# A change to a kernel

A Trainium2 kernel in raw Bass. Each change is traced through the code before it is run; then its result is given, and at the end why.

## The inputs

From the reference program:

~~~python
D_MODEL = 2048
BATCH = 1
SEQ = 256
DEPTH = 2
CTX_LEN = 256
GRID_W = 64
Q_BLOCK = 128
ROPE_THETA = 10000.0
EPS = 1e-6
GQA_HEADS = 8
GQA_KV_HEADS = 2
GQA_GROUP = GQA_HEADS // GQA_KV_HEADS
GQA_HEAD_DIM = 128
GQA_WIDTH = GQA_HEADS * GQA_HEAD_DIM
MLA_HEADS = 8
MLA_NOPE_DIM = 128
MLA_ROPE_DIM = 64
MLA_QK_DIM = MLA_NOPE_DIM + MLA_ROPE_DIM
MLA_V_DIM = 128
MLA_Q_RANK = 512
MLA_KV_RANK = 512
MLA_WIDTH = MLA_HEADS * MLA_V_DIM
D_MIX = GQA_WIDTH + MLA_WIDTH
IN_SIZES = (GQA_WIDTH, GQA_KV_HEADS * GQA_HEAD_DIM, GQA_KV_HEADS * GQA_HEAD_DIM, GQA_WIDTH,
            MLA_Q_RANK, MLA_KV_RANK, MLA_ROPE_DIM, MLA_WIDTH)
D_IN = GQA_WIDTH + 2 * GQA_KV_HEADS * GQA_HEAD_DIM + GQA_WIDTH + MLA_Q_RANK + MLA_KV_RANK + MLA_ROPE_DIM + MLA_WIDTH
D_POOL = D_MODEL // 2
D_ATTN = D_MODEL // 2
D_MIX_2 = D_POOL + D_ATTN
POOL_WINDOWS = (2, 4, 8, 16)
N_POOL_GROUPS = len(POOL_WINDOWS)
POOL_GROUP = D_POOL // N_POOL_GROUPS
DIFF_HEAD_DIM = 64
ROPE_BASE = 10000.0
def setup_inputs(seed=0):
    out = dict(first_inputs(seed))
    for name, value in second_inputs(seed + 1).items():
        if name != "x":
            out[name + "_2"] = value
    return out
def setup_inputs(seed=0):
    import zlib
    import numpy as np
    out = dict(_drawn_inputs(seed))
    spreads = {}
    factors = {'ctx': 3.554,
     'b_ada': 8.0,
     'norm_g': 8.0,
     'q_gain': 8.0,
     'k_gain': 8.0,
     'cq_gain': 8.0,
     'ckv_gain': 8.0,
     'w_uq': 3.374,
     'norm_w_2': 3.827,
     'pool_scale_2': 5.988,
     'q_norm_w_2': 8.0,
     'k_norm_w_2': 8.0,
     'lambda_q1_2': 3.451,
     'lambda_k1_2': 8.0,
     'lambda_k2_2': 7.483,
     'subln_w_2': 35.187}
    for name, (base, spread) in spreads.items():
        noise = np.random.default_rng([zlib.crc32(name.encode()), seed]).standard_normal(out[name].shape)
        drawn = base * np.exp(spread * noise) if base else spread * noise
        out[name] = __import__('jax').numpy.asarray(drawn.astype(out[name].dtype))
    for name, factor in factors.items():
        out[name] = (out[name] * factor).astype(out[name].dtype)
    return out
~~~

## The kernel

This version passes the check below. Parts that the changes do not touch are left out, as marked.

~~~python
from contextlib import ExitStack
import numpy as np
import concourse.bass as bass
from concourse import mybir
P = 128
D = 2048
KC = D // P
S = 256
T = 2 * S
HEADS = 8
HD = 128
KV_HEADS = 2
GQA_GROUP = HEADS // KV_HEADS
RANK = 512
RC = RANK // P
LAYERS = 4
EPS = 1e-6
GRID_W = 64
WINDOWS = (2, 4, 8, 16)
PAD = 8
SLOT = 1024
RAW = 4
SPL = 2
KS = 4
GF = 256
ADA_UNIT = 2048
ADA_ROWS = 3 * D // P
ADA_BLOCKS = 3 * D // 512
ADA_FIRST = 8
ADA_RING = 6
OPEN_UNITS = 4 * ADA_FIRST
ADA_SPANS = ((1, 1), (1, 2), (2, 0), (2, 1), (2, 2), (3, 1), (3, 2))
ADA_QUADS = ADA_FIRST + 4 * len(ADA_SPANS)
MOD_SPANS = ((0, 2), (1, 0), (3, 0))
MOD_COLS = 1024
MOD_BLOCKS = tuple((layer, part, half) for layer, part in MOD_SPANS for half in range(2))
MOD_TILES = MOD_COLS // P
ADA_ORDER = (0, 4, 1, 5, 2, 6, 3, 7, 8, 9, 10, 11)
F32 = mybir.dt.float32
F32R = mybir.dt.float32r
ALU = mybir.AluOpType
ACT = mybir.ActivationFunctionType
AX = mybir.AxisListType
BY_QUARTER = tuple((j, s) for s in range(4) for j in range(2))
PAIRED = ((0, 0), (1, 0), (0, 1), (1, 1), (0, 2), (0, 3), (1, 2), (1, 3))
IN_TURN = tuple((j, s) for j in range(2) for s in range(4))
LAT = slice(S, T)
ALL = slice(0, T)
def lam_init(layer):
    return 0.8 - 0.6 * float(np.exp(-0.3 * layer))
def plan_phases():
# ... lines 52 to 54 left out
    def add(kind, **kw):
        ph = dict(kind=kind, at=dict(at), **kw)
        phases.append(ph)
        return ph
    def linear(name, layer, pairs, toks, mode, evac, dst, ada=0, sync=False, heads=None, att=None, sub=None,
# ... lines 60 to 74 left out
        if sub:
            at["sub"] += HEADS
    def attention(layer, comps, scale, slots, both, wide=False):
        spans = [(q0 + qt * P, nk) for q0, nk in ([(S, T), (0, S)] if both else [(S, T)]) for qt in range(S // P)]
        if wide:
            steps = [(2 * pair + e, q0, nk) for pair in range(HEADS // 2) for q0, nk in spans for e in range(2)]
        else:
            steps = [(h, q0, nk) for h in range(HEADS) for q0, nk in spans]
        a = dict(steps=steps, comps=comps, scale=scale, at0=at["att"], qk0=at["qk"], layer=layer, wide=wide)
        assert wide or len(steps) + 1 <= slots
        at["att"] += len(steps)
        at["qk"] += len(steps) * comps
        return a
    def all_stages(groups):
        return {4 * g + s: (kind, j, s) for g, (kind, j) in groups.items() for s in range(4)}
# ... lines 90 to 94 left out
    for layer in range(LAYERS):
        both = layer % 2 == 0
        toks = ALL if both else LAT
        if layer > 0:
            add("root", layer=layer)
            add("apply", layer=layer, name="ada")
            at["apply"] += KC
        q_heads = {7: ("q", 0, 0), 8: ("q", 1, 0), 9: ("q", 0, 1), 11: ("q", 1, 1), 12: ("q", 2, 0), 14: ("q", 2, 1)}
        if layer < 2:
# ... lines 104 to 119 left out
            def count_ranks():
                at["step"] += RC
                at["ms"] += RC
                at["root"] += 1
                at["apply"] += RC
            count_ranks()
# ... lines 126 to 163 left out
def squares(name, group):
    return name in ("q", "k") or (name == "kv" and group == 0)
def build(nc, dram, out):
    PH = plan_phases()
    SLOTS = PH[-1]["end"]["slot"]
    ctx = ExitStack()
    with ctx:
        cursor = [(nc.sbuf_base + 31) // 32 * 32]
        def place(name, shape, dt=F32, at=None):
            words = int(np.prod(shape[1:]))
            if at is None:
                at = cursor[0]
                cursor[0] += (words * 4 + 31) // 32 * 32
                assert cursor[0] <= nc.sbuf_usable_end, (name, cursor[0])
            return nc.alloc_sbuf_tensor_at(name, shape, dt, offset=at)
# ... lines 179 to 195 left out
        Q = place("mix_a", [P, HEADS, T])
        G = place("mix_b", [P, HEADS, T])
# ... lines 198 to 214 left out
        PERM_HEADS = (consts[:, 3, :], consts[:, 5, :])
        PERM_MLA = consts[:, 4, :]
# ... lines 217 to 223 left out
        lam = place("lambda", [P, 8])
        stat = place("softmax_stats", [P, 8, 4])
        eps_col = place("eps", [P, 1])
        x_ms = place("x_mean_square", [P, 8])
        x_rs = place("x_root", [P, 8])
        q_ms = place("q_mean_square", [P, 64])
        q_rs = place("q_root", [P, 64])
        lamv = pool_s[:, :, :].rearrange("p b n -> p (b n)")[:, 0:512].rearrange("p (a b d) -> p a b d", a=4, b=2)
        M = ctx.enter_context(nc.psum_tensor("products", [P, 4, 512], F32))
        SC = ctx.enter_context(nc.psum_tensor("scores", [P, 2, 512], F32))
        B = ctx.enter_context(nc.psum_tensor("turned", [P, 512], F32))
        AD = ctx.enter_context(nc.psum_tensor("modulation", [P, 512], F32))
        def sem(name):
            return ctx.enter_context(nc.semaphore(name))
# ... lines 238 to 253 left out
        x_tile, x_tile_sq, x_gained, x_gain_sum = sem("x_tile"), sem("x_tile_sq"), sem("x_gained"), sem("x_gain_sum")
        x_sums, x_var, x_rooted = sem("x_sums"), sem("x_var"), sem("x_rooted")
        x_inverse, x_spread, x_final = sem("x_inverse"), sem("x_spread"), sem("x_final")
        sums_done, k_rooted, k_normed = sem("sums_done"), sem("k_rooted"), sem("k_normed")
# ... lines 258 to 271 left out
        N_CONST = 16 * 4
        N_TABLES = 16 * 4
        X_IN = {0: 64, 1: 160, 2: 192, 3: 208}
        KR_CHUNK = 12
        ADA_AFTER = (1, 1, 5, 5)
        ADA_COLUMN = 6
        HANDED = ("start", "attn", "ysplit")
        def handed_over(pi, eng):
            ph = PH[pi]
            if pi > 0 and (ph["kind"] in HANDED or ph.get("sync")):
                for s in ends.values():
                    eng.wait_ge(s, pi)
        def rounds(ph, body):
            for i in range(ph["pairs"]):
                body(i)
        def columns_ready(layer, parts):
            if layer == 0 and parts == 2:
                return ada_ready, ADA_FIRST
            if (layer, parts - 1) in ADA_SPANS:
                return ada_ready, ADA_FIRST + ADA_SPANS.index((layer, parts - 1)) + 1
            return mod_ready, 2 * MOD_SPANS.index((layer, parts - 1)) + 2
        def span_of(quad):
            return (quad - ADA_FIRST) // 4, (quad - ADA_FIRST) % 4
        FREE = []
# ... lines 296 to 306 left out
        SWAPS, SWAP_DMAS = {}, [0]
        HEAD_AT, KNORMS, GROUP_FREED, HEADS_DONE, KROOTS_DONE, FD_AT = {}, [0], [], {}, {}, {}
# ... lines 309 to 335 left out
        def rank_places(ph):
            name = ph["ranks"]
            if name == "cq":
                toks = ph["toks"]
                return toks, craw[:, 0:RC, toks], cqh[:, :, toks], c_low[:, 0:RC, toks], 2, 2, 3, SC[:, 0, :]
            return ALL, craw[:, RC:2 * RC, :], ckh[:, :, :], c_low[:, RC:2 * RC, :], 0, 4, 5, SC[:, 1, :]
        XS = (0, 1, 3, 4)
        def xs(t):
            return tmp[:, XS[t % 4], :]
        x_acc = tmp[:, 0, :]
        def square_place(t):
            return x_acc if t == 0 else tmp[:, 1 + (t - 1) % 4, :]
        gained = pool_s[:, :, 0:S]
        swapped = pool_s[:, :, 0:S]
        def opens(ph, i):
            return ph["at"]["slot"] == 0 and i == 0
        def quad_bank(b):
            return (AD, B)[b % 2]
        def unit_place(u):
            if u < OPEN_UNITS:
                r = u % ADA_RING
                place = ada_w[:, r - 4, :] if r >= 4 else \
                    (Q, G)[r // 2][:, 4 * (r % 2):4 * (r % 2) + 4, :].rearrange("p t n -> p (t n)")
                return place, ada_landed[r], u // ADA_RING + 1
            return ada_w[:, u % 2, :], ada_landed[4 + u % 2], OPEN_UNITS // ADA_RING + (u - OPEN_UNITS) // 2 + 1
        PIECES, BLOCK_END, UNITS_DONE, BLOCKS_DONE = {}, {}, {}, {}
# ... lines 362 to 374 left out
        BLOCKS_BY_UNITS = {4 * q + 4: ph["at"]["mod"] // KC for ph in PH if ph.get("ada")
                           for q in range(ph["at"]["ada"], ph["at"]["ada"] + ph["ada"])}
        OUT_FIRST = {ph["at"]["mod"] // KC: ph["at"]["slot"] for ph in PH
                     if ph.get("name") == "out" and ph["layer"] == 0}
        def split_beside(pi, t, split):
            beside = {5: {3: 1, 5: 2, 7: 3, 10: 4, 13: 5}, 3: {3: 1, 7: 2, 11: 3}}[PH[pi + 1]["ahead"]]
            if t in beside:
                split(PH[pi + 1]["at"]["slot"] + beside[t])
        def slot_plan(ph, i):
            if opens(ph, i):
                return BY_QUARTER
            return PAIRED if ph["ahead"] and i == 0 else IN_TURN
        def group_end(ph, i, j):
            return max(k for k, (g, _) in enumerate(slot_plan(ph, i)) if g == j) + 1
        def evac_slot(ph, i):
            return group_end(ph, i, 0)
        def q_columns(a, comps, layer):
            v = a[:, 0:32 * comps].rearrange("p (h t c) -> p h t c", t=4, c=comps)
            return v if layer % 2 == 0 else v[:, :, 2:4, :]
        def att_step(ph, slot):
            if not ph.get("att"):
                return None
            s = slot - ph["att"]["first"]
            return s if s <= len(ph["att"]["steps"]) else None
        def scale_col(a, h, q0, e):
            return (h * 4 + q0 // P) * a["comps"] + e
# ... lines 401 to 403 left out
            def slot(n):
                if n >= RAW:
                    sp.wait_ge(slot_used, n - RAW + 1)
                sp.dma_start(raw[:, n % RAW, :], ws[n, :, :]).then_inc(raw_landed[n % RAW], 16)
                if n in SWAPS:
                    swap(*SWAPS[n])
                for p in PIECES.get(n - 1, ()):
                    piece(p)
            def piece(p):
                if p >= 2:
                    sp.wait_ge(mod_used, p - 1)
                if p < 2 or UNITS_DONE[p] > UNITS_DONE[p - 2]:
                    sp.wait_ge(ada_used, UNITS_DONE[p])
                sp.dma_start(mod_w[:, p % 2, :], dram["mod_slots"][p, :, :]).then_inc(mod_landed[p % 2], 16)
            def swap(layer, kind, j, e):
                sp.wait_ge(freed_dve, GROUP_FREED[e])
                if kind == "k":
                    sp.wait_ge(k_normed, KNORMS[e] + 1)
                if e > 0:
                    sp.wait_ge(roped, e)
                buf = {"q": (Q, G), "k": (kb, k2)}[kind][layer // 2]
                half = 64 if layer < 2 else 16
                for p in range(0, P, half):
                    sp.dma_start(swapped[p:p + half, :, :], buf[p ^ half:(p ^ half) + half, 2 * j:2 * j + 2, LAT]
                                 ).then_inc(perm_done, 16)
            def unit(u):
                place, landed, _ = unit_place(u)
                if BLOCKS_DONE.get(u, 0) > 0:
                    sp.wait_ge(mod_col, BLOCKS_DONE[u])
                used = u + 1 - (ADA_RING if u < OPEN_UNITS else 2)
                if used > 0:
                    sp.wait_ge(ada_used, used)
                sp.dma_start(place, was[u, :, :]).then_inc(landed, 16)
            def x_again(layer, c0, c1):
                if layer == 0:
                    sp.dma_start(xT[:, c0:c1, :], dram["x0"][:, c0:c1, :]).then_inc(x_in, 16)
                    return
                sp.dma_start(xT[:, c0:c1, LAT], dram["x_scratch"][:, c0:c1, :]).then_inc(x_in, 16)
                if layer < 3:
                    sp.dma_start(xT[:, c0:c1, 0:S], dram["ctx2"][:, c0:c1, :]).then_inc(x_in, 16)
# ... lines 444 to 490 left out
        def _(pool):
            own_n = [0]
            def step(ins):
                ins.then_inc(own_pool, 1)
                own_n[0] += 1
            def own():
                pool.wait_ge(own_pool, own_n[0])
            step(nc.gpsimd.memset(pool_v[:, :, :], 0.0))
            for ph in PH:
# ... lines 500 to 503 left out
                for n_tile, t in enumerate((6, 7, 4, 5, 2, 3, 0, 1)):
# ... lines 505 to 507 left out
                    pool.wait_ge(freed_dve, 2 + ph["at"]["fd"] + n_tile // 2 + 1)
                    own()
                    step(nc.gpsimd.tensor_copy(pool_v[:, seg, PAD:PAD + S], v))
                    src, dst, width = pool_v, pool_s, 1
                    while width < w:
                        n = S + w - 2 * width
                        own()
                        step(nc.gpsimd.tensor_tensor(dst[:, seg, lo:lo + n], src[:, seg, lo:lo + n],
                                                     src[:, seg, lo + width:lo + width + n], ALU.add))
                        src, dst, width = dst, src, 2 * width
                    own()
                    step(nc.gpsimd.tensor_scalar(dst[:, seg, 0:S], src[:, seg, lo:lo + S], 1.0 / w, None, ALU.mult))
                    own()
                    for side, a in ((0, 0), (1, S - PAD)):
                        e = dst[:, seg, a:a + PAD]
                        step(nc.gpsimd.tensor_tensor(e, e, pool_edge[:, t // 2, seg, side, :], ALU.mult))
                    own()
                    nc.gpsimd.tensor_tensor(v, dst[:, seg, 0:S], v, ALU.subtract).then_inc(pooled, 1)
                    pool.wait_ge(pooled, 8 * (ph["layer"] - 2) + n_tile + 1)
                    nc.gpsimd.memset(pool_v[:, seg, PAD + S:], 0.0)
                    step(nc.gpsimd.memset(pool_v[:, seg, 0:PAD], 0.0))
        @block.scalar
        def _(act):
            own_n = [0]
            def high(n):
                if n >= SLOTS:
                    return
                act.wait_ge(raw_landed[n % RAW], 16 * (n // RAW + 1))
                if n >= SPL:
                    act.wait_ge(slot_used, n - SPL + 1)
                nc.scalar.copy(whi[:, n % SPL, :], raw[:, n % RAW, :]).then_inc(high_done, 1)
            def row_copy(b, units):
                if b > 0:
                    act.wait_ge(ada_col, b)
                if BLOCKS_BY_UNITS.get(units, 0) > 0:
                    act.wait_ge(mod_col, BLOCKS_BY_UNITS[units])
                act.wait_ge(ada_used, units)
                nc.scalar.copy(ada_row, (quad_bank(b) if b < ADA_FIRST else AD)[:, :]).then_inc(ada_rowed, 1)
            def block_row(n):
                if n - 2 not in BLOCK_END:
                    return
                b = BLOCK_END[n - 2]
                units = UNITS_DONE[KC * b]
                act.wait_ge(ada_col, ADA_FIRST + (units - OPEN_UNITS) // 16)
                if b > 0:
                    act.wait_ge(mod_col, b)
                act.wait_ge(mod_sum, b + 1)
                nc.scalar.copy(ada_row, AD[:, :]).then_inc(mod_rowed, 1)
            def mean_and_root(mean, root, src, inv):
                nc.scalar.activation(mean, src, ACT.Identity, scale=inv, bias=eps_col[:, 0:1])
                return nc.scalar.activation(root, src, ACT.Sqrt, scale=inv, bias=eps_col[:, 0:1])
            def take_squares(complete, half, n, count):
                act.wait_ge(slot_used, complete)
                if count > 0:
                    act.wait_ge(sums_done, count)
                    if KNORMS[count]:
                        act.wait_ge(k_normed, KNORMS[count])
                nc.scalar.activation(tmp[:, 0:2, 0:n], M[:, 2 * half:2 * half + 2, 0:n],
                                     ACT.Square).then_inc(squared, 1)
            def rank_side(ph, k):
                if not ph.get("ranks"):
                    return
                at = ph["at"]
                toks, raw_c, high_c, _, sq, root, mean, sums = rank_places(ph)
                w = toks.stop - toks.start
                if k == 0:
                    act.wait_ge(t_free, 1 + at["tfull"])
                    act.wait_ge(ada_col, ADA_FIRST + span_of(at["ada"])[0])
                    for t in range(RC):
                        if t >= 2:
                            act.wait_ge(ms_done, at["ms"] + t - 1)
                        nc.scalar.activation(tmp[:, sq + t % 2, 0:w], raw_c[:, t, :], ACT.Square).then_inc(sq_done, 1)
                if k == 1:
                    act.wait_ge(ms_done, at["ms"] + RC)
                    mean_and_root(tmp[:, mean, 0:w], tmp[:, root, 0:w], sums[:, 0:w], 1.0 / RANK).then_inc(root_done, 1)
                if k == 3:
                    for t in range(RC):
                        act.wait_ge(scaled, at["apply"] + t + 1)
                        nc.scalar.copy(high_c[:, t, :], raw_c[:, t, :]).then_inc(part_high, 1)
            def shift_chunk(layer, t, done):
                r, c = layer * ADA_ROWS + t, 2 * (layer // 2)
                act.wait_ge(scaled, done)
                for st in range(2):
                    tk = slice(st * S, (st + 1) * S)
                    last = nc.scalar.activation(hh[:, t, tk], xs(t)[:, tk], ACT.Identity,
                                                bias=adaT[:, r, c + st:c + st + 1])
                last.then_inc(part_high, 1)
            def root_table():
                nc.scalar.activation(stat[:, 7, 3:4], eps_col[:, 0:1], ACT.Sqrt)
            def x_root(layer):
                n = 6 if layer == 2 else 4
                if layer == 0:
                    root_table()
                act.wait_ge(x_var, layer + 1)
                nc.scalar.activation(x_rs[:, 0:n], x_ms[:, 0:n], ACT.Sqrt).then_inc(x_rooted, 1)
            def opening(evac):
                act.wait_ge(ends["dve"], 1)
                act.wait_ge(x_in, 16)
                for t in range(KC):
                    if t >= 5:
                        act.wait_ge(x_added, t - 4)
                    nc.scalar.activation(square_place(t), xT[:, t, :], ACT.Square).then_inc(sq_done, 1)
                x_root(0)
                act.wait_ge(const_in, N_CONST)
                row_copy(0, 4)
                high(0)
                high(1)
                row_copy(1, 8)
                for c in range(4):
                    for t in range(4 * c, 4 * c + 4):
                        shift_chunk(0, t, t + 1)
                    for b in (2 * c + 2, 2 * c + 3):
                        if b < ADA_FIRST:
                            row_copy(b, 4 * b + 4)
                            high(b)
                    if c == 1:
                        act.wait_ge(lam_sum, 1)
                        nc.scalar.activation(lam[:, 4:8], lam[:, 0:4], ACT.Exp).then_inc(lam_exp, 1)
                high(8)
                evac(0, 0)
                evac(0, 1)
            def head_side(ph, k):
                kind, j, s = ph["heads"].get(k, (None, 0, 0))
                if s != 1:
                    return
                e = HEAD_AT[(ph["layer"], kind, j)]
                comps, inv = (1, 1.0 / HD) if ph["layer"] < 2 else (2, 1.0 / 64)
                if kind == "k":
                    act.wait_ge(sums_done, e + 1)
                    mean_and_root(tmp[:, 2:4, :], tmp[:, 0:2, :], SC[:, :, :], inv).then_inc(k_rooted, 1)
                elif j == 3:
                    act.wait_ge(sums_done, e + 1)
                    v = lambda a: q_columns(a, comps, ph["layer"])
                    mean_and_root(v(q_ms), v(q_rs), v(SC[:, 0, :]), inv).then_inc(q_rooted, 1)
            def att_copy(a, s, src, dst, old):
                nk = a["steps"][s][2]
                act.wait_ge(tr_done, a["at0"] + s + 1)
                if s >= old:
                    act.wait_ge(o_done, a["at0"] + s - old + 1)
                nc.scalar.copy(dst[:, 0:nk], src[:, 0:nk]).then_inc(pt_done, 1)
            def att_exp(a, s, ring, t0):
                h, q0, nk = a["steps"][s]
                comps = a["comps"]
                for c in range(s * comps, (s + 1) * comps):
                    act.wait_ge(max_done, a["qk0"] + c + 1)
                    if c >= ring:
                        act.wait_ge(tr_done, a["at0"] + (c - ring) // comps + 1)
                    src = (M if a["wide"] else SC)[:, c % ring, 0:nk]
                    k = scale_col(a, h, q0, c - s * comps)
                    nc.scalar.activation(tmp[:, t0 + c % ring, 0:nk], src, ACT.Exp,
                                         scale=a["scale"] if a["wide"] else q_rs[:, k:k + 1],
                                         bias=stat[:, c % 8, 1:2],
                                         accum_out=stat[:, c % 8, 2:3]).then_inc(exp_done, 1)
            def att_side(ph, slot):
                s = att_step(ph, slot)
                if s is None:
                    return
                a = ph["att"]
                copy_first = a["comps"] == 2
                if s >= 1 and copy_first:
                    att_copy(a, s - 1, B, tmp[:, 4, :], 1)
                if s < len(a["steps"]):
                    att_exp(a, s, 2, 2)
                if s >= 1 and not copy_first:
                    att_copy(a, s - 1, B, tmp[:, 4, :], 1)
# ... lines 673 to 692 left out
            for pi, ph in enumerate(PH):
                at, kind = ph["at"], ph["kind"]
                handed_over(pi, act)
                if kind == "start":
# ... lines 697 to 700 left out
                    for c in range(2):
                        nc.scalar.copy(stat[:, 7, c:c + 1], sc32[:, c, 0:1]).then_inc(freed_act, 1)
                elif kind == "root":
                    x_root(ph["layer"])
                elif kind == "apply" and ph["name"] == "ada":
# ... lines 706 to 713 left out
                elif kind == "linear":
                    n0, par0 = at["slot"], at["group"] % 2
                    n = ph["toks"].stop - ph["toks"].start
                    def evac(i, j):
# ... lines 718 to 721 left out
                        if ph["evac"] == "res" and ph["layer"] == 1:
# ... lines 723 to 725 left out
                            for t in range(2):
# ... lines 727 to 735 left out
                                nc.scalar.activation(dst, xT[:, 2 * g + t, LAT], ACT.Square,
                                                     scale=cols[:, c:c + 1]).then_inc(x_gained, 1)
                            return
                        if ph["evac"] == "res" and ph["layer"] < LAYERS - 1 and 2 * i + j == 2 * ph["pairs"] - 1:
# ... lines 740 to 784 left out
                elif kind == "ysplit":
                    layer = ph["layer"]
                    for t in range(2 * HEADS):
                        src = (Q if t < HEADS else G)[:, t % HEADS, ph["toks"]]
                        nc.scalar.copy(hh[:, t, ph["toks"]], src).then_inc(y_high, 1)
                        split_beside(pi, t, high)
                    if layer == 1:
# ... lines 792 to 801 left out
        def _(dve):
            own_n = [0]
            def step(ins):
                ins.then_inc(own_dve, 1)
                own_n[0] += 1
            def own():
                dve.wait_ge(own_dve, own_n[0])
            def low(n):
                if n >= SLOTS:
                    return
                dve.wait_ge(high_done, n + 1)
                nc.vector.tensor_tensor(wlo[:, n % SPL, :], raw[:, n % RAW, :], whi[:, n % SPL, :].bitcast(F32),
                                        ALU.subtract).then_inc(low_done, 1)
            def ada_columns(b):
                dve.wait_ge(ada_col, b + 1)
                src = quad_bank(b)[:, 0:16].rearrange("p (m c) -> p m c", m=4)
                dst = adaT[:, :, :].rearrange("p (b m) c -> p b m c", m=4)
                bias = adaB[:, :].rearrange("p (b m) -> p b m", m=4)
                to = ADA_ORDER[b]
                for c in range(4):
                    last = nc.vector.tensor_tensor(dst[:, to, :, c], src[:, :, c], bias[:, to, :], ALU.add)
                last.then_inc(ada_ready, 1)
            def span_columns(span):
                dve.wait_ge(ada_col, ADA_FIRST + span + 1)
                layer, part = ADA_SPANS[span]
                r = layer * ADA_ROWS + part * KC
                src = AD[:, 0:64].rearrange("p (m b c) -> p b m c", m=4, b=4)
                dst = adaT[:, r:r + KC, :].rearrange("p (b m) c -> p b m c", m=4)
                bias = adaB[:, r:r + KC].rearrange("p (b m) -> p b m", m=4)
                for c in range(4):
                    last = nc.vector.tensor_tensor(dst[:, :, :, c], src[:, :, :, c], bias, ALU.add)
                last.then_inc(ada_ready, 1)
            def pieces(n):
                for p in PIECES.get(n, ()):
                    b, chunk = p // KC, p % KC
                    cond = 2 * (MOD_BLOCKS[b][0] // 2)
                    if chunk == 0 and b > 0:
                        dve.wait_ge(mod_col, b)
                        if b in OUT_FIRST:
                            dve.wait_ge(slot_used, OUT_FIRST[b])
                    dve.wait_ge(mod_landed[p % 2], 16 * (p // 2 + 1))
                    if chunk > 0:
                        dve.wait_ge(mod_used, p)
                        own()
                    for st in range(2):
                        w, c, acc = mod_w[:, p % 2, :], sc32[:, chunk, cond + st:cond + st + 1], mod_acc[:, st, :]
                        if chunk == 0:
                            ins = nc.vector.tensor_scalar(acc, w, c, None, ALU.mult)
                        else:
                            ins = nc.vector.scalar_tensor_tensor(acc, w, c, acc, ALU.mult, ALU.add)
                        if st == 0:
                            step(ins)
                    ins.then_inc(mod_used, 1)
            def block_columns(n):
                if n - 3 not in BLOCK_END:
                    return
                b = BLOCK_END[n - 3]
                layer, part, half = MOD_BLOCKS[b]
                r = layer * ADA_ROWS + part * KC + half * MOD_TILES
                dve.wait_ge(mod_col, b + 1)
                src = AD[:, 0:16].rearrange("p (m c h) -> p m c h", m=4, c=2)
                dst = adaT[:, r:r + MOD_TILES, :].rearrange("p (h m) c -> p m h c", m=4)
                bias = adaB[:, r:r + MOD_TILES].rearrange("p (h m) -> p m h", m=4)
                for st in range(2):
                    last = nc.vector.tensor_tensor(dst[:, :, :, 2 * (layer // 2) + st], src[:, :, st, :], bias, ALU.add)
                last.then_inc(mod_ready, 1)
            def inverse_begin(r, v):
                step(nc.vector.reciprocal(r, r))
                own()
                step(nc.vector.tensor_tensor(v, v, r, ALU.mult))
            def inverse_root(r, v, begun=False):
                if not begun:
                    inverse_begin(r, v)
                own()
                step(nc.vector.scalar_tensor_tensor(v, v, -0.5, r, ALU.mult, ALU.mult))
                own()
                return nc.vector.scalar_tensor_tensor(r, v, 1.5, r, ALU.add, ALU.mult)
            def rank_side(ph, k):
                if not ph.get("ranks"):
                    return
                at = ph["at"]
                toks, raw_c, high_c, low_c, _, root, mean, _ = rank_places(ph)
                w = toks.stop - toks.start
                if k == 1:
                    dve.wait_ge(root_done, at["root"] + 1)
                    step(inverse_root(tmp[:, root, 0:w], tmp[:, mean, 0:w]))
                if k == 2:
                    own()
                    for t in range(RC):
                        c = COL[ph["ranks"]] + RC * ph["layer"] + t
                        x = raw_c[:, t, :]
                        nc.vector.scalar_tensor_tensor(x, x, cols[:, c:c + 1], tmp[:, root, 0:w],
                                                       ALU.mult, ALU.mult).then_inc(scaled, 1)
                if k == 3:
                    for t in range(RC):
                        dve.wait_ge(part_high, PARTS[PH.index(ph)] + t + 1)
                        nc.vector.tensor_tensor(low_c[:, t, :], raw_c[:, t, :], high_c[:, t, :].bitcast(F32),
                                                ALU.subtract).then_inc(part_low, 1)
            def scales(layer, t0, t1):
                r, c, g = layer * ADA_ROWS + KC, 2 * (layer // 2), COL["norm_g"] + KC * layer
                for st in range(2):
                    step(nc.vector.scalar_tensor_tensor(mod_scale[:, t0:t1, st], adaT[:, r + t0:r + t1, c + st], 1.0,
                                                        cols[:, g + t0:g + t1], ALU.add, ALU.mult))
            def scale_chunk(t):
                for st in range(2):
                    tk = slice(st * S, (st + 1) * S)
                    last = nc.vector.scalar_tensor_tensor(xs(t)[:, tk], xT[:, t, tk], mod_scale[:, t, st:st + 1],
                                                          SC[:, 1, tk], ALU.mult, ALU.mult)
                last.then_inc(scaled, 1)
            def x_root(layer):
                v, r = x_ms[:, 0:4], x_rs[:, 0:4]
                dve.wait_ge(x_sums, layer + 1)
                if layer != 2:
                    nc.vector.tensor_scalar(v, SC[:, 0, 0:4], 1.0 / D, EPS, ALU.mult, ALU.add).then_inc(x_var, 1)
                else:
                    step(nc.vector.tensor_scalar(x_ms[:, 0:2], SC[:, 0, 0:2], 1.0 / D, EPS, ALU.mult, ALU.add))
                    step(nc.vector.tensor_scalar(x_ms[:, 4:6], SC[:, 0, 2:4], 1.0 / D, EPS, ALU.mult, ALU.add))
                    step(nc.vector.tensor_scalar(x_ms[:, 2:4], SC[:, 0, 4:6], 1.0 / D, None, ALU.mult))
                    own()
                    nc.vector.scalar_tensor_tensor(x_ms[:, 2:4], x_ms[:, 4:6], EPS, x_ms[:, 2:4], ALU.mult,
                                                   ALU.add).then_inc(x_var, 1)
                    v, r = x_ms[:, 0:6], x_rs[:, 0:6]
                dve.wait_ge(x_rooted, layer + 1)
                inverse_root(r, v).then_inc(x_inverse, 1)
            def low_chunk(layer, t, done):
                r, c = layer * ADA_ROWS + t, 2 * (layer // 2)
                dve.wait_ge(part_high, done)
                for st in range(2):
                    tk = slice(st * S, (st + 1) * S)
                    last = nc.vector.scalar_tensor_tensor(hl[:, t, tk], xs(t)[:, tk], adaT[:, r, c + st:c + st + 1],
                                                          hh[:, t, tk].bitcast(F32), ALU.add, ALU.subtract)
                last.then_inc(part_low, 1)
            def lambda_sums():
                dve.wait_ge(table_in, N_TABLES)
                step(nc.vector.tensor_tensor(lamv[:, :, 0, :], lamv[:, :, 0, :], lamv[:, :, 1, :], ALU.mult))
                own()
                nc.vector.reduce_sum(lam[:, 0:4], lamv[:, :, 0, :], AX.X).then_inc(lam_sum, 1)
            def lambdas():
                dve.wait_ge(lam_exp, 1)
                for l in range(2):
                    step(nc.vector.scalar_tensor_tensor(
                        lam[:, l:l + 1], lam[:, 4 + 2 * l + 1:6 + 2 * l], -lam_init(l),
                        lam[:, 4 + 2 * l:5 + 2 * l], ALU.add, ALU.subtract))
                    c = COL["subln"] + l
                    step(nc.vector.tensor_scalar(cols[:, c:c + 1], cols[:, c:c + 1], 1.0 - lam_init(l), None,
                                                 ALU.mult))
            def opening(evac):
                for t in range(1, KC):
                    dve.wait_ge(sq_done, t + 1)
                    if t > 1:
                        dve.wait_ge(x_added, t - 1)
                    nc.vector.tensor_tensor(x_acc, x_acc, square_place(t), ALU.add).then_inc(x_added, 1)
                x_root(0)
                dve.wait_ge(const_in, N_CONST)
                ada_columns(0)
                low(0)
                low(1)
                ada_columns(1)
                for c in range(4):
                    dve.wait_ge(ada_ready, 2 * c + 2)
                    scales(0, 4 * c, 4 * c + 4)
                    if c == 0:
                        dve.wait_ge(x_spread, 1)
                    own()
                    for t in range(4 * c, 4 * c + 4):
                        scale_chunk(t)
                        if t % 4:
                            low_chunk(0, t - 1, t)
                    low_chunk(0, 4 * c + 3, 4 * c + 4)
                    if c == 0:
                        lambda_sums()
                    if c == 2:
                        lambdas()
                    for b in (2 * c + 2, 2 * c + 3):
                        if b < ADA_FIRST:
                            ada_columns(b)
                            low(b)
                low(8)
                evac(0, 0)
                evac(0, 1)
            def head_side(ph, k):
# ... lines 983 to 992 left out
                if kind == "k" and s == 2:
                    step(inverse_root(tmp[:, 0:2, :], tmp[:, 2:4, :], begun=True))
                    own()
                    x = buf[:, 2 * j:2 * j + 2, :]
                    nc.vector.tensor_tensor(x, x, tmp[:, 0:2, :], ALU.mult).then_inc(k_normed, 1)
                if kind == "q" and j == 3 and s == 1:
                    dve.wait_ge(q_rooted, layer + 1)
                    v = lambda a: q_columns(a, comps, layer)
                    step(inverse_root(v(q_rs), v(q_ms)))
                    own()
                    scale = HD ** -0.5 if layer < 2 else 64 ** -0.5
                    nc.vector.tensor_scalar(v(q_rs), v(q_rs), scale, None, ALU.mult).then_inc(q_scaled, 1)
                if s == (3 if kind == "k" else 2 if j == 3 else 1):
                    dve.wait_ge(perm_done, 16 * SWAP_DMAS[e + 1])
# ... lines 1007 to 1013 left out
            def rotate(x, other, scratch, table, tiles):
                cos = table[:, 0:1, :].to_broadcast([P, tiles, S])
                sin = table[:, 1:2, :].to_broadcast([P, tiles, S])
                step(nc.vector.tensor_tensor(scratch, other, sin, ALU.mult))
                step(nc.vector.tensor_tensor(x, x, cos, ALU.mult))
                own()
                return nc.vector.tensor_tensor(x, x, scratch, ALU.add)
            def att_max(a, s, ring):
# ... lines 1022 to 1024 left out
                for c in range(c0, c0 + comps):
                    dve.wait_ge(sc_done, a["qk0"] + c + 1)
                    src = (M if a["wide"] else SC)[:, c % ring, 0:nk]
                    step(nc.vector.reduce_max(stat[:, c % 8, 0:1], src, AX.X))
                    own()
                    if a["wide"]:
                        last = nc.vector.tensor_scalar(stat[:, c % 8, 1:2], stat[:, c % 8, 0:1], -a["scale"], None,
                                                       ALU.mult)
                    else:
                        k = scale_col(a, h, q0, c - c0)
                        last = nc.vector.tensor_scalar(stat[:, c % 8, 1:2], stat[:, c % 8, 0:1],
                                                       q_rs[:, k:k + 1], -1.0, ALU.mult, ALU.mult)
                    last.then_inc(max_done, 1)
            def att_weights(a, s, ring, t0):
# ... lines 1039 to 1042 left out
                for c in range(c0, c0 + comps):
                    step(nc.vector.reciprocal(stat[:, c % 8, 3:4], stat[:, c % 8, 2:3]))
                own()
                p0, r0 = tmp[:, t0 + c0 % ring, 0:nk], stat[:, c0 % 8, 3:4]
                if comps == 1:
                    nc.vector.tensor_scalar(p0, p0, r0, None, ALU.mult).then_inc(p_done, 1)
                else:
                    l, r1 = a["layer"] - 2, stat[:, (c0 + 1) % 8, 3:4]
                    step(nc.vector.tensor_tensor(r1, r1, lam[:, l:l + 1], ALU.mult))
                    step(nc.vector.tensor_scalar(p0, p0, r0, None, ALU.mult))
                    own()
                    nc.vector.scalar_tensor_tensor(p0, tmp[:, t0 + (c0 + 1) % ring, 0:nk], r1, p0,
                                                   ALU.mult, ALU.add).then_inc(p_done, 1)
            def att_output(a, s, o):
                h, q0, _ = a["steps"][s]
                dve.wait_ge(o_done, a["at0"] + s + 1)
                if a["wide"]:
                    g = G[:, h, q0:q0 + P]
                    nc.vector.tensor_tensor(g, o, g, ALU.mult).then_inc(o_read, 1)
                else:
                    dst = (Q if a["comps"] == 1 else G)[:, h, q0:q0 + P]
                    nc.vector.tensor_copy(dst, o).then_inc(o_read, 1)
# ... lines 1065 to 1082 left out
            def sub_side(ph, k):
                if not ph["sub"] or k % 2 == 0:
                    return
                t, toks = k // 2, ph["toks"]
                w = toks.stop - toks.start
                dve.wait_ge(sub_root, ph["at"]["sub"] + t + 1)
                step(inverse_root(tmp[:, 2, 0:w], tmp[:, 3, 0:w]))
                own()
                c = COL["subln"] + ph["layer"] - 2
                g = G[:, t, toks]
                nc.vector.scalar_tensor_tensor(g, g, cols[:, c:c + 1], tmp[:, 2, 0:w], ALU.mult,
                                               ALU.mult).then_inc(sub_normed, 1)
            for pi, ph in enumerate(PH):
                at, kind = ph["at"], ph["kind"]
                handed_over(pi, dve)
                if kind == "start":
                    step(nc.vector.memset(eps_col[:, :], EPS))
                    for c in range(2):
                        nc.vector.memset(stat[:, 4, c:c + 1], 0.0).then_inc(freed_dve, 1)
                    nc.vector.memset(stat[:, 5, 0:1], 0.0).then_inc(t_free, 1)
                    nc.vector.memset(sc32[:, :, :], 0.0).then_inc(cond_zero, 1)
                elif kind == "root":
                    layer = ph["layer"]
                    dve.wait_ge(*columns_ready(layer, 2))
                    scales(layer, 0, KC)
                    if layer == 2:
                        own()
                        g = COL["final"]
                        step(nc.vector.tensor_tensor(mod_scale[:, :, 1], mod_scale[:, :, 1], cols[:, g:g + KC],
                                                     ALU.mult))
                    x_root(layer)
                elif kind == "apply":
                    layer = ph["layer"]
                    own()
                    dve.wait_ge(x_spread, layer + 1)
                    for t in range(KC):
# ... lines 1119 to 1299 left out
                elif kind == "ysplit":
                    for t in range(2 * HEADS):
                        src = (Q if t < HEADS else G)[:, t % HEADS, ph["toks"]]
                        dve.wait_ge(y_high, 2 * HEADS * ph["layer"] + t + 1)
                        nc.vector.tensor_tensor(hl[:, t, ph["toks"]], src, hh[:, t, ph["toks"]].bitcast(F32),
                                                ALU.subtract).then_inc(y_low, 1)
                        split_beside(pi, t, low)
# ... lines 1307 to 1309 left out
        def _(pe):
            def three(o, pairs, first, last, skip=False):
                for q, (a, b) in enumerate(pairs):
                    ins = nc.tensor.matmul(o, a, b, start=first and q == 0, stop=last and q == 2,
                                           skip_group_check=skip)
                return ins
            def rank_side(ph, k):
                if not ph.get("ranks") or k != 0:
                    return
                toks, _, _, _, sq, _, _, sums = rank_places(ph)
                w = toks.stop - toks.start
                for t in range(RC):
                    pe.wait_ge(sq_done, ph["at"]["step"] + t + 1)
                    nc.tensor.matmul(sums[:, 0:w], ONES, tmp[:, sq + t % 2, 0:w], start=t == 0,
                                     stop=t == RC - 1).then_inc(ms_done, 1)
            def free_half(g):
                if g >= 2:
                    pe.wait_ge(*FREE[g - 2])
            def feature_chunk(n, half, kk, ks, rhs_h, rhs_l, w, first, last, tiles=2):
                wh = whi[:, n % SPL, :].rearrange("p (k f) -> p k f", k=ks)
                wl = wlo[:, n % SPL, :].rearrange("p (k f) -> p k f", k=ks)
                for t in range(tiles):
                    f = slice(t * P, (t + 1) * P)
                    ins = three(M[:, 2 * half + t, 0:w], [(wh[:, kk, f], rhs_h), (wh[:, kk, f], rhs_l),
                                                          (wl[:, kk, f], rhs_h)], first, last)
                return ins
            def token_chunk(n, half, kk, xh, xl, first, last):
                wh = whi[:, n % SPL, :].rearrange("p (k f) -> p k f", k=KS)
                wl = wlo[:, n % SPL, :].rearrange("p (k f) -> p k f", k=KS)
                for t in range(4):
                    tk = slice(t * P, (t + 1) * P)
                    o = M[:, 2 * half + t // 2, (t % 2) * GF:(t % 2 + 1) * GF]
                    ins = three(o, [(xh[:, tk], wh[:, kk, :]), (xl[:, tk], wh[:, kk, :]), (xh[:, tk], wl[:, kk, :])],
                                first and t % 2 == 0, last, skip=True)
                return ins
            def token_sums(a, col, first):
                for tt in range(a.shape[-1] // P):
                    ins = nc.tensor.matmul(SC[:, 0, col + tt:col + tt + 1], a[:, tt * P:(tt + 1) * P], ONES[:, 0:1],
                                           start=first and tt == 0, stop=True, skip_group_check=True)
                return ins
            def x_broadcast(layer):
                pe.wait_ge(x_inverse, layer + 1)
                for tt in range(4):
                    ins = nc.tensor.matmul(SC[:, 1, tt * P:(tt + 1) * P], x_rs[:, tt:tt + 1].to_broadcast([P, P]),
                                           IDENT, start=True, stop=True)
                if layer == 2:
                    for tt in range(2):
                        ins = nc.tensor.matmul(SC[:, 0, S + tt * P:S + (tt + 1) * P],
                                               x_rs[:, 4 + tt:5 + tt].to_broadcast([P, P]), IDENT,
                                               start=True, stop=True)
                ins.then_inc(x_spread, 1)
            def ada_unit(u):
                q = u % 4
                place, landed, count = unit_place(u)
                pe.wait_ge(landed, 16 * count)
                if q == 0 and u >= 8:
                    pe.wait_ge(ada_ready, u // 4 - 1)
                bank = quad_bank(u // 4)
                for j in range(4):
                    ins = nc.tensor.matmul(bank[32 * j:32 * j + 32, :], sc32[:, 4 * q + j, :],
                                           place[:, j * 512:(j + 1) * 512], start=q == 0, stop=q == 3)
                ins.then_inc(ada_used, 1)
            def ada_cols(b):
                pe.wait_ge(ada_rowed, b + 1)
                if b == 0:
                    pe.wait_ge(const_in, N_CONST)
                for m in range(4):
                    ins = nc.tensor.matmul(quad_bank(b)[:, 4 * m:4 * m + 4], ada_row[:, m * P:(m + 1) * P], sel[:, :],
                                           start=True, stop=True)
                ins.then_inc(ada_col, 1)
# ... lines 1380 to 1392 left out
            def span_cols(span):
                pe.wait_ge(ada_rowed, ADA_FIRST + span + 1)
                conds = IDENT.rearrange("p (j r) -> p j r", j=4)[:, :, 0:4]
                for m in range(4):
                    ins = nc.tensor.matmul(AD[:, 16 * m:16 * m + 16], ada_row[:, m * P:(m + 1) * P], conds,
                                           start=True, stop=True)
                ins.then_inc(ada_col, 1)
# ... lines 1400 to 1414 left out
            def block_cols(n):
                if n - 2 not in BLOCK_END:
                    return
                pe.wait_ge(mod_rowed, BLOCK_END[n - 2] + 1)
                first = IDENT.rearrange("p (j r) -> p j r", j=4)[:, :, 0:1]
                for m in range(4):
                    ins = nc.tensor.matmul(AD[:, 4 * m:4 * m + 4], ada_row[:, m * P:(m + 1) * P], first,
                                           start=True, stop=True)
                ins.then_inc(mod_col, 1)
# ... lines 1424 to 1477 left out
            def att_transpose(a, s, p, o):
                nk = a["steps"][s][2]
                pe.wait_ge(p_done, a["at0"] + s + 1)
                for kt in range(nk // P):
                    k = slice(kt * P, (kt + 1) * P)
                    ins = nc.tensor.transpose(o[:, k], p[:, k], IDENT)
                ins.then_inc(tr_done, 1)
            def att_values(a, s, pt, o):
                h, _, nk = a["steps"][s]
                pe.wait_ge(pt_done, a["at0"] + s + 1)
                v, hc = (vm, h) if a["wide"] else ((vb, h // GQA_GROUP) if a["comps"] == 1 else (v2, h))
                for kt in range(nk // P):
                    ins = nc.tensor.matmul(o, v[:, kt, hc * HD:(hc + 1) * HD], pt[:, kt * P:(kt + 1) * P],
                                           start=kt == 0, stop=kt == nk // P - 1)
                ins.then_inc(o_done, 1)
# ... lines 1493 to 1509 left out
            def sub_side(ph, k):
                if not ph["sub"] or k % 2:
                    return
                t, w = k // 2, ph["toks"].stop - ph["toks"].start
                pe.wait_ge(sub_sq, ph["at"]["sub"] + t + 1)
                nc.tensor.matmul(SC[:, 0, 0:w], ONES, tmp[:, 2, 0:w], start=True, stop=True).then_inc(sub_sum, 1)
# ... lines 1516 to 1536 left out
                    def opening():
                        for u in range(8):
                            ada_unit(u)
                            if u == 3:
                                pe.wait_ge(x_added, KC - 1)
                                token_sums(x_acc, 0, True).then_inc(x_sums, 1)
                            if u == 4:
                                ada_cols(0)
                            if u == 5:
                                x_broadcast(0)
                        ada_cols(1)
                        for c in range(1, 4):
                            for k in range(8):
                                ada_unit(8 * c + k)
                                if k >= 2:
                                    opening_part(8 * (c - 1) + k - 2)
                                if k == 4:
                                    ada_cols(2 * c)
                            opening_part(8 * (c - 1) + 6)
                            ada_cols(2 * c + 1)
                            opening_part(8 * (c - 1) + 7)
                        for h in range(24, 32):
                            opening_part(h)
                            if h == 31:
                                head_side(ph, 7)
# ... lines 1562 to 1700 left out
COL_SIZES = dict(q_gain=2, k_gain=2, cq=2 * RC, ckv=2 * RC, norm_g=4 * KC, final=KC, pool_scale=16, q_norm=2,
                 k_norm=2, subln=2)
COL, N_COLS = {}, 0
# ... lines 1704 to 1706 left out
def tables():
# ... lines 1708 to 1716 left out
    col = np.tile(np.arange(GRID_W, dtype=f), S // GRID_W)
    def rope(width, half):
        nf = width // 4
        inv = f(10000.0) ** (-np.arange(nf, dtype=f) / f(nf))
# ... lines 1721 to 1743 left out
def weight_slots(i):
    out = []
    def groups(w, cols=None, wide=GF, paired=None):
        rows = KS * GF // wide
        w = w if cols is None else w[:, cols]
        k, f = w.shape
        w = w.reshape(k // (rows * P), rows, P, f // wide, wide)
        w = w.transpose(3, 0, 2, 1, 4).reshape(-1, P, SLOT)
        out.append(np.concatenate([w[[4 * j + s for j, s in paired]], w[8:]]) if paired else w)
    for layer in range(2):
# ... lines 1754 to 1758 left out
        groups(w, np.tile(np.arange(o[6], o[7]), 2), P)
# ... lines 1760 to 1777 left out
def columns(v):
    return v.reshape(-1, P).T
def layout(i):
    def tiles(x):
        return np.ascontiguousarray(x.reshape(-1, KC, P).transpose(2, 1, 0))
# ... lines 1783 to 1807 left out
def kernel(**inputs):
    import concourse.bacc as bacc
    from concourse.bass_utils import run_bass_kernel_spmd
    arrays = layout({k: np.asarray(v) for k, v in inputs.items()})
    nc = bacc.Bacc("TRN2", target_bir_lowering=False, num_devices=1)
    dram = {k: nc.dram_tensor(k, v.shape, F32, kind="ExternalInput").ap() for k, v in arrays.items()}
    dram["x_scratch"] = nc.dram_tensor("x_scratch", (P, KC, S), F32, kind="Internal").ap()
    out = nc.dram_tensor("out", (P, KC, S), F32, kind="ExternalOutput").ap()
    build(nc, dram, out)
    r = run_bass_kernel_spmd(nc, [arrays], core_ids=[0])
    return np.ascontiguousarray(r.results[0]["out"].transpose(2, 1, 0)).reshape(1, S, D)
~~~

## The check

Each version is built for the chip and then run in the instruction-level simulator with its race detector on. The run must end, and the outputs must be finite and agree with the reference within bounds. A version can fail by a data race, a semaphore race, a deadlock, NaN or inf, wrong values, a read of memory that it has not written, or a refusal by the build. The simulator fills memory that was never written with NaN and refuses most reads of bytes that still belong to an earlier tile.

## Change 1, to the kernel above

~~~diff
--- before.py
+++ after.py
@@ -555,7 +555,7 @@
                 nc.scalar.copy(ada_row, AD[:, :]).then_inc(mod_rowed, 1)
             def mean_and_root(mean, root, src, inv):
                 nc.scalar.activation(mean, src, ACT.Identity, scale=inv, bias=eps_col[:, 0:1])
-                return nc.scalar.activation(root, src, ACT.Sqrt, scale=inv, bias=eps_col[:, 0:1])
+                return nc.scalar.activation(root, src, ACT.Abs_reciprocal_sqrt, scale=inv, bias=eps_col[:, 0:1])
             def take_squares(complete, half, n, count):
                 act.wait_ge(slot_used, complete)
                 if count > 0:
@@ -593,13 +593,13 @@
                                                 bias=adaT[:, r, c + st:c + st + 1])
                 last.then_inc(part_high, 1)
             def root_table():
-                nc.scalar.activation(stat[:, 7, 3:4], eps_col[:, 0:1], ACT.Sqrt)
+                nc.scalar.activation(stat[:, 7, 3:4], eps_col[:, 0:1], ACT.Abs_reciprocal_sqrt)
             def x_root(layer):
                 n = 6 if layer == 2 else 4
                 if layer == 0:
                     root_table()
                 act.wait_ge(x_var, layer + 1)
-                nc.scalar.activation(x_rs[:, 0:n], x_ms[:, 0:n], ACT.Sqrt).then_inc(x_rooted, 1)
+                nc.scalar.activation(x_rs[:, 0:n], x_ms[:, 0:n], ACT.Abs_reciprocal_sqrt).then_inc(x_rooted, 1)
             def opening(evac):
                 act.wait_ge(ends["dve"], 1)
                 act.wait_ge(x_in, 16)
~~~

### Trace

1. The diff, hunk by hunk.
- Hunk 1, `mean_and_root`: the second activation changes from `ACT.Sqrt` to `ACT.Abs_reciprocal_sqrt`. It writes `tmp` roots or `q_rs`.
- Hunk 2a, `root_table`: the same change on a [P, 1] write to `stat[:, 7, 3:4]`.
- Hunk 2b, `x_root` on ScalarE: the same change on `x_rs[:, 0:n]`, n = 4, or 6 in layer 2.
- No shape, bank, semaphore or wait moves. No VectorE line is in the diff.

2. Ordering of `x_root`. ScalarE waits `x_var >= layer + 1`, writes `x_rs`, then increments `x_rooted`. VectorE waits `dve.wait_ge(x_rooted, layer + 1)` before `inverse_root(r, v)`. The instruction is the same ACTIVATE with the same operands, so each access keeps its order. In its printed calls `mean_and_root` likewise returns the activation that carries `root_done`, `k_rooted` or `q_rooted`. Categories B, C and D gain nothing from the diff.

3. Legality of the new function. Sources and destinations are as before: SBUF `x_ms`, or PSUM `SC` read as fp32 with SBUF written. The Trainium skill (ScalarE: Activation LUTs) warns of accuracy issues in `Rsqrt` and `Reciprocal`; it does not say anything of `Abs_reciprocal_sqrt`. A refusal by the builder cannot be derived from the printed lines.

4. `root_table`: is its value used? It writes `stat[:, 7, 3:4]` from `eps_col`, ahead of the opening's wait on `x_var`, seemingly to bring the table in early. 1/sqrt(1e-6) = 1000 is finite, and `eps_col` was written before `ends["dve"]` reached 1, which `opening` waits for. In attention, `att_weights` writes column 3 by `nc.vector.reciprocal(stat[:, c % 8, 3:4], ...)` before using it. This place closes.

5. What does the consumer expect in `r`? `inverse_begin` runs `reciprocal(r, r)` and `v = v * r`. `inverse_root` then runs `v = v * -0.5 * r` and `r = (v + 1.5) * r`.
- Before: r = sqrt(v), its reciprocal is 1/sqrt(v), then v becomes -0.5·v·(1/v) = -0.5, and r = 1/sqrt(v): one Newton step.
- After: r = 1/sqrt(v), and the unchanged `reciprocal` turns it back into sqrt(v). Then v becomes v^1.5, then -0.5·v², and r = (1.5 - 0.5·v²)·sqrt(v).
- At v = 1 both give 1, and near 1 they agree to first order. At v = 4 the new result is -13 where 0.5 is right. For every v above sqrt(3) the sign is negative.

6. Is v far from 1 in the first trip, layer 0? `x0` holds all 512 tokens. The inputs multiply `ctx` by 3.554. If drawn at unit spread, its mean square is about 12.6, so r = (1.5 - 79.4)·3.55, about -277, where 0.28 is right. The context columns of `SC[:, 1, :]` then scale `xs(t)` through `scale_chunk` by about -980 times the right amount. `norm_g` carries a factor of 8 as well. The base draws are not printed, so these sizes are estimates.

7. A middle trip: q heads in layer 0. `mean_and_root(v(q_ms), v(q_rs), v(SC[:, 0, :]), inv)` goes to `inverse_root(v(q_rs), v(q_ms))`, with no compensation before `q_scaled`. `head_side` for k is partly left out, but it ends in `inverse_root(..., begun=True)`, whose Newton lines are unchanged. With inputs about 1000 times too large or with gain 8, v is far above sqrt(3), so `q_rs` is negative and grows as v^2.5.

8. Does this stay finite? `att_max` takes `reduce_max` of the scores and sets bias = -q_rs·max. `att_exp` computes exp(q_rs·s + bias) = exp(q_rs·(s - max)). With negative `q_rs` the exponent is |q_rs|·(max - s), positive for every score but the largest. Even v = 64 gives |q_rs| about 16000/11.3, so a gap of 0.1 exceeds 88 and exp overflows to inf. `accum_out` becomes inf, `reciprocal` gives 0, and `tensor_scalar(p0, p0, r0, ...)` forms inf·0 = NaN. For context rows the product in the bias can also overflow before exp.

9. Other places: the rank roots use the same `mean_and_root` into `inverse_root`, so `craw` is scaled wrongly too. In layers 1 to 3 `x_root` repeats the fault on streams already ruined.

10. Weighing. Wrong norms are certain: ScalarE now delivers the inverse root and VectorE still inverts it. Wrong finite values come first arithmetically, but the negative `q_rs` defeats the max subtraction already in layer 0 and drives the softmax to inf and NaN. The forecast is NaN or inf; finite wrong values is second, and a refusal of the function name is a distant third.

Verdict before the run: it produces NaN or inf (chance of passing: 2 in 100).

### Result

The version produced NaN or inf.

~~~text
NonfiniteError: dt.float32@scores_set:[[1024, 128], [1, 512]]_acted has 65474 nonfinite elements, 99.9053955078125%
~~~

## Trying a fix

Step 5 found it: `reciprocal(r, r)` inverts an already inverse root. The message's 65474 nonfinite elements, of 128 × 512 in `scores_set`, likely belong to step 8's `att_exp`. The shared `inverse_begin` must drop that reciprocal; its other lines already form a Newton step.

~~~diff
--- before.py
+++ after.py
@@ -867,5 +867,4 @@
                 last.then_inc(mod_ready, 1)
             def inverse_begin(r, v):
-                step(nc.vector.reciprocal(r, r))
                 own()
                 step(nc.vector.tensor_tensor(v, v, r, ALU.mult))
~~~

With r near 1/sqrt(v), the remaining lines give r·(1.5 − 0.5·v·r²), positive and refined, for every printed caller. `own_n` falls by one with each removed increment, so `own()` still matches, and it stays ahead of the write to `v`. The main risks are a left-out caller that inverts a root itself, or a left-out root still made by `Sqrt`. The table's accuracy is a smaller one, since the Newton step squares its error. Chance of passing: 90 in 100.

The patched version passed the check.

The run confirms that the patched version builds, ends and gives outputs within bounds; it was not run on a chip. It cures the fault and keeps all the new activations. The `own()` left before `v * r` is more order than the printed callers need, since their `v` is written before a ScalarE semaphore for which they wait. The run does not show which activation overflowed, nor test the two hunks alone. No other printed place needs mending.

## Why change 1 failed

The rule is the code's own arithmetic: `reciprocal(r, r)` in `inverse_begin` belongs to an operand that holds a square root. Before the change `ACT.Sqrt` supplied one. A Newton step for the inverse root takes its estimate uninverted, and the lines after the reciprocal are that step. A chip doing the same arithmetic would be harmed too; that was not run.

The trace in hindsight. Step 5 decided it, and step 8 carried it to an overflow; that the overflow is the one in `att_exp` is a likely reading, which no run settles. Steps 5 and 8 hold, and their numbers recount: -13 at v = 4, a sign change at sqrt(3), about 16000 at v = 64. Step 8 is exact arithmetic, though, and leaves exp(0) = 1 at the largest score of each row, while the message leaves only 62 finite elements for 128 rows. If the overflow is in `att_exp`, some rows lost that value too, perhaps by the rounding of the large product. Step 4 rested on the left-out increment of `ends["dve"]`, steps 6 and 7 on unprinted base draws, and step 7 also on partly printed `head_side`. The patched version's pass settles step 3's doubt whether the build takes the new function, and shows that the left-out part of `head_side` needs no further edit for the check.

To carry over. When an activation's function is changed so that it returns a different quantity, follow its output through every consumer's arithmetic, here the reciprocal and Newton step, and evaluate it at a value away from 1.
